# A change to a kernel

A Trainium2 kernel in Tile. Each change is traced through the code before it is run; then its result is given, and at the end why.

## The inputs

From the reference program:

~~~python
D_MODEL = 1024
BATCH = 1
SEQ = 512
DEPTH = 1
DEC_BATCH = 1
DEC_SEQ = 1024
PAST_LEN = 128
N_FOURIER_GROUPS = 4
FOURIER_GROUP_DIM = 128
FOURIER_WIDTH = N_FOURIER_GROUPS * FOURIER_GROUP_DIM
N_RET_HEADS = 8
RET_QK_DIM = 64
RET_V_DIM = 128
RET_QK_WIDTH = N_RET_HEADS * RET_QK_DIM
RET_V_WIDTH = N_RET_HEADS * RET_V_DIM
CHUNK = 128
ROPE_THETA = 10000.0
D_FF = 2816
CONV_WIDTH = 3
NORM_EPS = 1e-6
GN_EPS = 1e-5
IN_SPLITS = [FOURIER_WIDTH, RET_QK_WIDTH, RET_QK_WIDTH, RET_V_WIDTH, RET_V_WIDTH, D_MODEL, D_MODEL]
IN_WIDTH = sum(IN_SPLITS)
kernel_name = "hybrid_fnet_retention_convglu_encoder"
_drawn_inputs = setup_inputs
def setup_inputs(seed: int = 0) -> dict:
    key = jax.random.key(seed)
    ks = jax.random.split(key, 16)
    f32 = jnp.float32
    gamma0 = 1.0 - 2.0 ** (-5.0 - np.arange(N_RET_HEADS, dtype=np.float32))
    logit0 = jnp.asarray(np.log(gamma0 / (1.0 - gamma0)).astype(np.float32))
    decay_logit = logit0[None, None, :] + 0.05 * jax.random.normal(ks[7], (DEPTH, 2, N_RET_HEADS), f32)
    return {
        "x_prompt": jax.random.normal(ks[0], (BATCH, SEQ, D_MODEL), f32),
        "x_sample": jax.random.normal(ks[1], (DEC_BATCH, DEC_SEQ, D_MODEL), f32),
        "norm1_g": 1.0 + 0.02 * jax.random.normal(ks[2], (DEPTH, D_MODEL), f32),
        "w_in": jax.random.normal(ks[3], (DEPTH, D_MODEL, IN_WIDTH), f32) * D_MODEL ** -0.5,
        "w_four_proj": jax.random.normal(ks[4], (DEPTH, FOURIER_WIDTH, D_MODEL), f32) * FOURIER_WIDTH ** -0.5,
        "w_ret_proj": jax.random.normal(ks[5], (DEPTH, RET_V_WIDTH, D_MODEL), f32) * RET_V_WIDTH ** -0.5,
        "w_out": jax.random.normal(ks[6], (DEPTH, D_MODEL, D_MODEL), f32) * D_MODEL ** -0.5,
        "ret_decay_logit": decay_logit,
        "norm2_g": 1.0 + 0.02 * jax.random.normal(ks[8], (DEPTH, D_MODEL), f32),
        "w_up": jax.random.normal(ks[9], (DEPTH, D_MODEL, 2 * D_FF), f32) * D_MODEL ** -0.5,
        "conv_w": jax.random.normal(ks[10], (DEPTH, CONV_WIDTH, D_FF), f32) * CONV_WIDTH ** -0.5,
        "conv_b": 0.01 * jax.random.normal(ks[11], (DEPTH, D_FF), f32),
        "w_down": jax.random.normal(ks[12], (DEPTH, D_FF, D_MODEL), f32) * D_FF ** -0.5,
        "final_norm_g": 1.0 + 0.02 * jax.random.normal(ks[13], (D_MODEL,), f32),
    }
def setup_inputs(seed=0):
    import zlib
    import numpy as np
    out = dict(_drawn_inputs(seed))
    spreads = {}
    factors = {'norm1_g': 3.409, 'norm2_g': 4.077, 'conv_b': 23.395, 'final_norm_g': 7.509}
    for name, (base, spread) in spreads.items():
        noise = np.random.default_rng([zlib.crc32(name.encode()), seed]).standard_normal(out[name].shape)
        drawn = base * np.exp(spread * noise) if base else spread * noise
        out[name] = __import__('jax').numpy.asarray(drawn.astype(out[name].dtype))
    for name, factor in factors.items():
        out[name] = (out[name] * factor).astype(out[name].dtype)
    return out
~~~

## The kernel

This version passes the check below.

~~~python
from contextlib import ExitStack
import numpy as np
import concourse.bass as bass
from concourse import mybir
F32 = mybir.dt.float32
F32R = mybir.dt.float32r
AF = mybir.ActivationFunctionType
ALU = mybir.AluOpType
PSUM = bass.MemoryType.PSUM
DRAM = bass.MemoryType.DRAM
P = 128
KD = 8
TC = 512
FF = 22
HEADS = 8
EPS = 1e-6
GN_EPS = 1e-5
LOG2E = 1.4426950408889634
SEQS = ((0, 4, 0, 1), (4, 8, 1, 2))
SL_F, SL_GA, SL_GRET, SL_QKV, SL_GB = 0, 4, 12, 20, 36
SL_RP, SL_WO, SL_UP, SL_DN = 44, 52, 60, 104
N_SLABS = 126
C_ID, C_CS, C_POS, C_SEL, C_END = 0, 128, 256, 260, 388
R_A1, R_A2, R_COS, R_SIN, R_END = 0, 128, 256, 512, 1024
V_G1, V_G2, V_GF, V_CW, V_CB, V_DL, V_END = 0, 8, 16, 24, 90, 112, 128
def emit(ctx, tc, x, wsl, wfour, tab, cst, rcst, vec, out):
    nc = tc.nc
    const = ctx.enter_context(tc.tile_pool(name="const", bufs=1))
    dram = ctx.enter_context(tc.tile_pool(name="spill", bufs=1, space=DRAM))
    upool = ctx.enter_context(tc.tile_pool(name="u", bufs=24))
    psp = ctx.enter_context(tc.tile_pool(name="ps", bufs=8, space=PSUM))
    def bank(cols=512):
        t = psp.tile([P, 512], F32, name="bank", tag="bank")
        return t if cols == 512 else t[:, :cols]
    cs = const.tile([P, C_END], F32, name="cs")
    vc = const.tile([P, V_END], F32, name="vc")
    ones = const.tile([P, 1], F32, name="ones")
    nc.gpsimd.memset(ones, 1.0)
    mhalf = const.tile([P, 8], F32, name="mhalf")
    nc.gpsimd.memset(mhalf, -0.5)
    two = const.tile([P, 1], F32, name="two")
    nc.gpsimd.memset(two, 2.0)
    ident = cs[:, C_ID:C_ID + P]
    nc.sync.dma_start(vc, vec)
    def spill(name):
        return dram.tile([P, TC], F32, name=name, tag=name)
    ma_d = [[spill(f"ma{n}_{t}") for t in range(3)] for n in range(KD)]
    sb_d = [[spill(f"sb{n}_{t}") for t in range(3)] for n in range(KD)]
    og_d = [[spill(f"og{n}_{t}") for t in range(3)] for n in range(KD)]
    x2_d = [[spill(f"xx{n}_{t}") for t in range(3)] for n in range(KD)]
    def utile(kind, dtype=F32R):
        return upool.tile([P, TC], dtype, name=kind, tag=kind)
    def split(h, l, src):
        nc.scalar.copy(h, src)
        nc.vector.tensor_tensor(l, src, h.bitcast(F32), op=ALU.subtract)
    state = {}
    def tmp(name):
        pool, tag, bufs = state["tmp"]
        return pool.tile([P, TC], F32, name=name, tag=tag, bufs=bufs)
    def slab(src, cols=1024):
        pool = state["w"]
        r = pool.tile([P, 1032], F32, name="wr", tag="wr", bufs=2)
        l = pool.tile([P, 1032], F32R, name="wl", tag="wl", bufs=state["nw"])
        h = pool.tile([P, 1032], F32R, name="wh", tag="wh", bufs=state["nw"])
        nc.sync.dma_start(r[:, :cols], src)
        split(h[:, :cols], l[:, :cols], r[:, :cols])
        return h, l
    def wslab(i):
        return slab(wsl[i])
    def mm3(o, lh, ll, rh, rl, first, last):
        nc.tensor.matmul(o, lh, rh, start=first, stop=False)
        nc.tensor.matmul(o, ll, rh, start=False, stop=False)
        nc.tensor.matmul(o, lh, rl, start=False, stop=last)
    def proj_steps(ps, w, act):
        for k in range(KD):
            c = slice(k * P, (k + 1) * P)
            mm3(ps, w[0][:, c], w[1][:, c], act[0][k], act[1][k], k == 0, k == KD - 1)
            if k in (2, 5):
                yield
    def proj(w, act):
        ps = bank()
        for _ in proj_steps(ps, w, act):
            pass
        return ps
    def rstd_cols(acc):
        ps = bank(4)
        for c in range(4):
            nc.tensor.matmul(ps[:, c:c + 1], acc[:, c * P:(c + 1) * P], ones, start=True, stop=True)
        v = const.tile([P, 4], F32, name="nv", tag="nv", bufs=1)
        r = const.tile([P, 4], F32, name="nr", tag="nr", bufs=9)
        nc.vector.tensor_scalar(v, ps, 1.0 / 1024.0, EPS, op0=ALU.mult, op1=ALU.add)
        nc.gpsimd.tensor_tensor(r, v, mhalf[:, 0:4], op=ALU.pow)
        return r
    def rstd_rows(r):
        ps = bank()
        for c in range(4):
            nc.tensor.matmul(ps[:, c * P:(c + 1) * P], r[:, c:c + 1].broadcast_to([P, P]), ident,
                             start=True, stop=True)
        return ps
    class SumSq:
        def __init__(self, first=None):
            self.acc, self.first = None, first
        def add(self, src):
            sq = self.first if self.acc is None and self.first is not None else tmp("sq")
            nc.scalar.activation(sq, src, AF.Square)
            if self.acc is None:
                self.acc = sq
            else:
                nc.vector.tensor_tensor(self.acc, self.acc, sq, op=ALU.add)
    bctx = ExitStack()
    rc = bctx.enter_context(tc.tile_pool(name="rc", bufs=1, reuse_waits="tile"))
    state.update(w=bctx.enter_context(tc.tile_pool(name="wB", bufs=1, reuse_waits="tile")), nw=5)
    fctx = ExitStack()
    pqp = fctx.enter_context(tc.tile_pool(name="pq", bufs=1, side="right", reuse_waits="tile"))
    f1ctx = ExitStack()
    fp = f1ctx.enter_context(tc.tile_pool(name="f1", bufs=13, side="right", reuse_waits="tile"))
    state["tmp"] = fp, "f2", 13
    u = [None] * 3
    rcol, rrow = [None] * 3, [None] * 3
    class Prep:
        def __init__(self, t):
            self.t = t
            self.ss = SumSq(rc.tile([P, R_END], F32, name="rs", tag="rs")[:, :TC] if t == 0 else None)
            self.xs = []
            u[t] = ([], [])
        def load(self, k):
            xs = tmp("xs") if self.t == 2 else utile(("uh", "ul")[self.t], F32)
            nc.sync.dma_start(xs, x[self.t, k])
            g = vc[:, V_G1 + k:V_G1 + k + 1]
            h, l = utile("uh"), utile("ul")
            nc.scalar.activation(h, xs, AF.Identity, scale=g)
            nc.vector.scalar_tensor_tensor(l, xs, g, h.bitcast(F32), op0=ALU.mult, op1=ALU.subtract)
            u[self.t][0].append(h)
            u[self.t][1].append(l)
            self.xs.append(xs)
        def square(self):
            self.ss.add(self.xs.pop(0))
        def both(self):
            for k in range(KD):
                self.load(k)
                self.square()
        def cols(self):
            rcol[self.t] = rstd_cols(self.ss.acc)
        def rows(self):
            ps = rstd_rows(rcol[self.t])
            rrow[self.t] = rc.tile([P, TC], F32, name=f"rrow{self.t}")
            nc.scalar.copy(rrow[self.t], ps)
    def f_slab(pr, kk):
        return wslab(SL_F + 2 * pr + kk)
    def f_mm(ps, g, t, k):
        c = slice((k % 4) * 256 + g % 2 * P, (k % 4) * 256 + (g % 2 + 1) * P)
        w = wf[g // 2][k // 4]
        mm3(ps, w[0][:, c], w[1][:, c], u[t][0][k], u[t][1][k], k == 0, k == KD - 1)
    ft = {}
    def f_evac(t, g, ps):
        ft[t, g] = fp.tile([P, TC], F32, name="ft", tag="f2")
        nc.scalar.copy(ft[t, g], ps)
    def f_proj(t, g):
        ps = bank()
        for k in range(KD):
            f_mm(ps, g, t, k)
        f_evac(t, g, ps)
    pq = {}
    z64 = [[fp.tile([P, n, 4], F32R, name=f"z64{i}{n}", bufs=1) for i in range(2)] for _, n, _, _ in SEQS]
    def channel_dft(si, pr):
        c0, ncs, t0, nt = SEQS[si]
        zt = []
        for c2 in range(ncs // 2):
            ps = bank()
            zh = fp.tile([P, 512], F32R, name="zh", tag="f2")
            zl = fp.tile([P, 512], F32R, name="zl", tag="f2")
            for j in range(2):
                c = 2 * c2 + j
                b = slice(j * 256, (j + 1) * 256)
                o = ps[:, b].rearrange("p (q g j) -> p q g j", q=2, g=2)
                for gi in range(2):
                    src = ft[t0 + c // 4, 2 * pr + gi]
                    nc.tensor.matmul(o[:, :, gi], src[:, (c % 4) * P:(c % 4 + 1) * P],
                                     cs[:, C_CS:C_CS + P], start=True, stop=True)
                r = rcol[t0 + c // 4][:, c % 4:c % 4 + 1]
                nc.scalar.activation(zh[:, b], ps[:, b], AF.Identity, scale=r)
                nc.vector.scalar_tensor_tensor(zl[:, b], ps[:, b], r, zh.bitcast(F32)[:, b],
                                               op0=ALU.mult, op1=ALU.subtract)
            for z, zz in ((zh, z64[si][0]), (zl, z64[si][1])):
                nc.vector.tensor_copy(zz[:, 2 * c2:2 * c2 + 2, 2 * pr:2 * pr + 2],
                                      z.bitcast(F32).rearrange("p (c q x) -> p c q x", c=2, q=2)[:, :, 1, 0:128:64])
            zt.append((zh, zl))
        return zt
    def sequence_dft(si, zts):
        c0, ncs, t0, nt = SEQS[si]
        spans = nt
        acc = {pr: [[bank(258) for _ in range(spans)] for _ in range(2)] for pr in zts}
        acc64 = [bank(258) for _ in range(spans)] if 1 in zts else []
        per = 4 // (2 * spans)
        for c in range(ncs):
            if c % per == 0:
                th, tl = slab(tab[si * 2 + c // per], 1032)
            b = (c % 2) * 256
            for pr, zt in zts.items():
                zh, zl = zt[c // 2]
                for q in range(2):
                    for s in range(spans):
                        col = ((c % per) * 2 * spans + q * spans + s) * 258
                        m = slice(b + q * P, b + (q + 1) * P)
                        args = (th[:, col:col + 258], tl[:, col:col + 258], c == 0, c == ncs - 1)
                        mm3(acc[pr][q][s], zh[:, m], zl[:, m], *args)
                        if q == 0 and pr == 1:
                            mm3(acc64[s][0:4], z64[si][0][:, c], z64[si][1][:, c], *args)
        w = spans * 258
        for pr in zts:
            for q in range(2):
                h = pqp.tile([P, w], F32R, name=f"pq{si}{pr}{q}h")
                l = pqp.tile([P, w], F32R, name=f"pq{si}{pr}{q}l")
                for s in range(spans):
                    m = slice(s * 258, (s + 1) * 258)
                    split(h[:, m], l[:, m], acc[pr][q][s])
                pq[si, pr, q] = h, l
        if not acc64:
            return
        m64 = fp.tile([P, 516], F32, name="m64", tag="m64", bufs=1)
        n64 = pqp.tile([P, w], F32R, name=f"n64{si}")
        for s in range(spans):
            nc.scalar.copy(m64[0:4, s * 258:(s + 1) * 258], acc64[s][0:4])
        for s in range(spans):
            m = slice(s * 258, (s + 1) * 258)
            ps = bank(258)
            nc.tensor.matmul(ps, cs[0:4, C_SEL:C_SEL + P], m64[0:4, m], start=True, stop=True)
            nc.scalar.copy(n64[:, m], ps)
            nc.vector.tensor_tensor(n64[32:64, m], ps[32:64], n64.bitcast(F32)[32:64, m], op=ALU.subtract)
        pq[si, 64] = n64
    preps = [Prep(0)]
    preps[0].load(0)
    wf = [[f_slab(0, 0)], [f_slab(1, 0)]]
    for k in range(1, KD):
        preps[0].load(k)
    for pr in range(2):
        wf[pr].append(f_slab(pr, 1))
    for k in range(KD):
        preps[0].square()
    nc.sync.dma_start(cs, cst)
    fps = [bank() for _ in range(4)]
    for k in range(KD):
        for g in range(4):
            f_mm(fps[g], g, 0, k)
    preps[0].cols()
    for g in range(4):
        f_evac(0, g, fps[g])
    preps.append(Prep(1))
    preps[1].both()
    f_proj(1, 0)
    z00 = channel_dft(0, 0)
    f_proj(1, 1)
    z01 = channel_dft(0, 1)
    preps[1].cols()
    preps.append(Prep(2))
    preps[2].both()
    sequence_dft(0, {0: z00, 1: z01})
    f_proj(2, 0)
    f_proj(2, 1)
    preps[2].cols()
    rs = rc.tile([P, R_END], F32, name="rs", tag="rs")
    nc.sync.dma_start(rs, rcst)
    def small(name, cols=16):
        return rc.tile([P, cols], F32, name=name)
    dl = vc[:, V_DL:V_DL + 16]
    a = const.tile([P, 16], F32, name="nv", tag="nv", bufs=1)
    e, z, z2, pl, l2 = (small(n) for n in ("de", "dz", "dz2", "dp", "dl2"))
    nc.vector.scalar_tensor_tensor(a, dl, -1.0, dl, op0=ALU.mult, op1=ALU.max)
    nc.vector.tensor_scalar(a, a, -LOG2E, None, op0=ALU.mult)
    nc.gpsimd.tensor_tensor(e, two.broadcast_to([P, 16]), a, op=ALU.pow)
    nc.vector.tensor_scalar(z, e, 2.0, None, op0=ALU.add)
    nc.vector.reciprocal(z2, z)
    nc.vector.tensor_tensor(z, e, z2, op=ALU.mult)
    nc.vector.tensor_tensor(z2, z, z, op=ALU.mult)
    nc.vector.tensor_scalar(pl, z2, 2.0 / 19.0, None, op0=ALU.mult)
    for m in (17, 15, 13, 11, 9, 7, 5, 3):
        nc.vector.scalar_tensor_tensor(pl, pl, 2.0 / m, z2, op0=ALU.add, op1=ALU.mult)
    nc.vector.scalar_tensor_tensor(pl, pl, 2.0, z, op0=ALU.add, op1=ALU.mult)
    nc.vector.tensor_scalar(z, dl, 0.0, None, op0=ALU.min)
    nc.vector.tensor_tensor(z, z, pl, op=ALU.subtract)
    nc.vector.tensor_scalar(l2, z, LOG2E, None, op0=ALU.mult)
    ex = rc.tile([P, 2, 2, 8], F32, name="ex")
    for which in range(2):
        for d in range(2):
            col = C_POS + 2 * which + d
            nc.vector.tensor_scalar(ex[:, which, d], l2[:, 8 * d:8 * d + 8], cs[:, col:col + 1], None, op0=ALU.mult)
    qk_dec = rc.tile([P, 2, 2, 8], F32, name="qk_dec")
    nc.gpsimd.tensor_tensor(qk_dec.rearrange("p a b c -> p (a b c)"), two.broadcast_to([P, 32]),
                            ex.rearrange("p a b c -> p (a b c)"), op=ALU.pow)
    nc.vector.tensor_scalar(qk_dec[:, 0], qk_dec[:, 0], 0.125, None, op0=ALU.mult)
    gx = small("gx", 8)
    nc.vector.tensor_scalar(gx[0:64], l2[0:64, 0:8], 128.0, None, op0=ALU.mult)
    nc.vector.tensor_scalar(gx[64:128], l2[64:128, 8:16], 128.0, None, op0=ALU.mult)
    g128 = small("g128", 8)
    nc.gpsimd.tensor_tensor(g128, two.broadcast_to([P, 8]), gx, op=ALU.pow)
    decD, decT = {}, {}
    def decay_d(hp):
        D = rc.tile([P, 2, P], F32, name="D", tag="D", bufs=4)
        for i in range(2):
            h = 2 * hp + i
            nc.vector.tensor_scalar(D[:, i], rs[:, R_A1:R_A1 + P], l2[:, h:h + 1], None, op0=ALU.mult)
            nc.vector.scalar_tensor_tensor(D[:, i], rs[:, R_A2:R_A2 + P], l2[:, 8 + h:9 + h], D[:, i],
                                           op0=ALU.mult, op1=ALU.add)
        D = D.rearrange("p h n -> p (h n)")
        decD[hp] = D
        for q in range(4):
            m = slice(64 * q, 64 * (q + 1))
            nc.gpsimd.tensor_tensor(D[:, m], two.broadcast_to([P, 64]), D[:, m], op=ALU.pow)
    def decay_t(hp):
        TD = rc.tile([P, 2, P], F32, name="TD", tag="TD", bufs=2)
        ps = bank(256)
        for i in range(2):
            h = 2 * hp + i
            nc.vector.tensor_copy(TD[:, i].rearrange("p (d j) -> p d j", d=2),
                                  qk_dec[:, 0, :, h].unsqueeze(2).broadcast_to([P, 2, 64]))
            nc.tensor.transpose(ps[:, i * P:(i + 1) * P], TD[:, i], ident)
        decT[hp] = TD.rearrange("p h n -> p (h n)")
        nc.vector.tensor_copy(decT[hp], ps)
    for hp in range(4):
        decay_d(hp)
    z10 = channel_dft(1, 0)
    for g in (2, 3):
        for t in (1, 2):
            f_proj(t, g)
    sequence_dft(1, {0: z10})
    sequence_dft(1, {1: channel_dft(1, 1)})
    for q in preps:
        q.rows()
    f1ctx.close()
    def gate(pool, tag, ps, t):
        sg = pool.tile([P, TC], F32, name="sg", tag=tag)
        nc.vector.tensor_tensor(sg, ps, rrow[t], op=ALU.mult)
        nc.scalar.activation(sg, sg, AF.Sigmoid)
        return sg
    f2ctx = ExitStack()
    f2 = f2ctx.enter_context(tc.tile_pool(name="f2", bufs=2, side="right", reuse_waits="tile"))
    for n in range(KD):
        wp = state["w"]
        ra = wp.tile([P, 1032], F32, name="wr", tag="wr", bufs=2)
        rb = f2.tile([P, 512], F32, name="rb", tag="rb")
        wl = wp.tile([P, 1032], F32R, name="wl", tag="wl", bufs=state["nw"])
        wh = wp.tile([P, 1032], F32R, name="wh", tag="wh", bufs=state["nw"])
        nc.sync.dma_start(ra[:, :640], wfour[n, :, 0:640])
        nc.sync.dma_start(rb[:, :512], wfour[n, :, 640:1152])
        nc.vector.tensor_tensor(ra[:, 0:256], ra[:, 0:256], rb[:, 0:256], op=ALU.add)
        nc.vector.tensor_tensor(ra[:, 256:512], ra[:, 256:512], rb[:, 256:512], op=ALU.subtract)
        split(wh[:, :640], wl[:, :640], ra[:, :640])
        nc.vector.tensor_copy(wh[64:96, 512:640], wl[64:96, 512:640])
        br = f2.tile([P, 3 * TC], F32, name="br", tag="br")
        for si, (c0, ncs, t0, nt) in enumerate(SEQS):
            S = nt * TC
            b = br[:, t0 * TC:t0 * TC + S]
            for s in range(nt):
                m = slice(s * 258, (s + 1) * 258)
                pe, po = bank(258), bank(258)
                for q, ps in ((0, pe), (1, po)):
                    for pr in range(2):
                        c = slice((2 * q + pr) * P, (2 * q + pr + 1) * P)
                        h, l = pq[si, pr, q]
                        mm3(ps, wh[:, c], wl[:, c], h[:, m], l[:, m], pr == 0, q == 1 and pr == 1)
                    if q == 0:
                        nc.tensor.matmul(ps, wh[:, 512:640], pq[si, 64][:, m], start=False, stop=True)
                ob = f2.tile([P, 258], F32, name="ob", tag="ob")
                nc.scalar.copy(ob, po)
                lo = s * 258
                hi = min(lo + 258, S // 2 + 1)
                nc.vector.tensor_tensor(b[:, lo:hi], pe[:, :hi - lo], ob[:, :hi - lo], op=ALU.add)
                rl, rh = max(lo, 1), min(hi, S // 2)
                nc.vector.tensor_tensor(b[:, S - rl:S - rh:-1], pe[:, rl - lo:rh - lo], ob[:, rl - lo:rh - lo],
                                        op=ALU.subtract)
        wga = wslab(SL_GA + n)
        for t in range(3):
            sg = gate(f2, "sga", proj(wga, u[t]), t)
            nc.vector.tensor_tensor(sg, sg, br[:, t * TC:(t + 1) * TC], op=ALU.mult)
            nc.sync.dma_start(ma_d[n][t], sg)
    f2ctx.close()
    fctx.close()
    sides = []
    def drive(main):
        for _ in main:
            for sd in list(sides):
                if next(sd, sides) is sides:
                    sides.remove(sd)
    rctx = ExitStack()
    rp = rctx.enter_context(tc.tile_pool(name="ret", bufs=2, side="right", reuse_waits="tile"))
    qbds = []
    for i in range(2):
        qbd = rp.tile([P, 2, P], F32, name=f"qbd{i}", tag=f"qbd{i}", bufs=1)
        nc.gpsimd.memset(qbd, 0.0)
        qbds.append(qbd)
    turn = [0]
    class Seq:
        def __init__(self, hp, si):
            self.hp, self.si = hp, si
            self.S, self.qd, self.os = {}, {}, {}
            self.st = None
        def s_tile(self, c):
            if c not in self.S:
                self.S[c] = rp.tile([P, 256], F32, name="S", tag="S", bufs=8)
            return self.S[c]
    def ret_chunk(sq, c, ps):
        hp = sq.hp
        c0, ncs, t0, nt = SEQS[sq.si]
        S = sq.S
        pr = rp.tile([P, 512], F32, name="pr", tag="pr")
        nc.scalar.activation(pr, ps, AF.Identity, scale=rcol[t0 + c // 4][:, c % 4:c % 4 + 1])
        v = pr[:, 256:512]
        t1 = rp.tile([P, 4, 2, 32], F32, name="t1", tag="t1")
        t2 = rp.tile([P, 4, 2, 32], F32, name="t2", tag="t2", bufs=1)
        cos = rs[:, R_COS + 32 * c:R_COS + 32 * (c + 1)]
        sin = rs[:, R_SIN + 64 * c:R_SIN + 64 * (c + 1)].rearrange("p (s j) -> p s j", s=2)
        nc.vector.tensor_tensor(t1.rearrange("p a s j -> p (a s) j"),
                                pr[:, 0:256].rearrange("p (a j) -> p a j", j=32),
                                cos.unsqueeze(1).broadcast_to([P, 8, 32]), op=ALU.mult)
        nc.vector.tensor_tensor(t2, pr[:, 0:256].rearrange("p (a s j) -> p a s j", s=2, j=32)[:, :, ::-1, :],
                                sin.unsqueeze(1).broadcast_to([P, 4, 2, 32]), op=ALU.mult)
        r = rp.tile([P, 384], F32, name="r", tag="r")
        t1f, t2f = (q.rearrange("p a s j -> p a (s j)") for q in (t1, t2))
        nc.vector.tensor_tensor(r[:, 0:256].rearrange("p (h d j) -> p h d j", h=2, d=2),
                                t1f[:, 0:2].unsqueeze(2).broadcast_to([P, 2, 2, 64]),
                                t2f[:, 0:2].unsqueeze(2).broadcast_to([P, 2, 2, 64]), op=ALU.add)
        rk = r[:, 256:384].rearrange("p (h j) -> p h j", h=2)
        nc.vector.tensor_tensor(rk, t1f[:, 2:4], t2f[:, 2:4], op=ALU.add)
        kd = rp.tile([P, 2, 2, 64], F32, name="kd", tag="kd")
        nc.gpsimd.tensor_tensor(kd, rk.unsqueeze(2).broadcast_to([P, 2, 2, 64]),
                                qk_dec[:, 1, :, 2 * hp:2 * hp + 2].rearrange("p d h -> p h d")
                                .unsqueeze(3).broadcast_to([P, 2, 2, 64]), op=ALU.mult)
        yield
        yield
        tp = bank(384)
        for i in (2, 0, 1):
            nc.tensor.transpose(tp[:, i * P:(i + 1) * P], r[:, i * P:(i + 1) * P], ident)
        kT = rp.tile([P, P], F32, name="kT", tag="kT")
        nc.scalar.copy(kT, tp[:, 256:384])
        qbd = qbds[turn[0] % 2]
        turn[0] += 1
        nc.scalar.copy(qbd[0:64, 0], tp[0:64, 0:P])
        nc.vector.tensor_copy(qbd[64:128, 1], tp[64:128, P:2 * P])
        qd = sq.qd[c] = rp.tile([P, 256], F32, name="qd", tag="qd", bufs=9)
        nc.vector.tensor_tensor(qd, tp[:, 0:256], decT[hp], op=ALU.mult)
        yield
        sp = bank(256)
        nc.tensor.matmul(sp, kT, qbd.rearrange("p h n -> p (h n)"), start=True, stop=True)
        sT = rp.tile([P, 256], F32, name="sT", tag="sT")
        nc.vector.scalar_tensor_tensor(sT, sp, 0.125, decD[hp], op0=ALU.mult, op1=ALU.mult)
        yield
        kvp = bank()
        for i in range(2):
            m = slice(i * P, (i + 1) * P)
            nc.tensor.matmul(kvp[:, 256 + i * P:256 + (i + 1) * P], kd[:, i].rearrange("p d j -> p (d j)"),
                             v[:, m], start=True, stop=True)
        for i in range(2):
            m = slice(i * P, (i + 1) * P)
            nc.tensor.matmul(kvp[:, m], sT[:, m], v[:, m], start=True, stop=True)
        if c == 0:
            nc.gpsimd.memset(sq.s_tile(0)[0:64], 0.0)
        if c + 1 < ncs:
            nxt = sq.s_tile(c + 1)
            if c == 0:
                nc.scalar.copy(nxt[0:64], kvp[0:64, 256:512])
            else:
                for i in range(2):
                    m = slice(i * P, (i + 1) * P)
                    nc.vector.scalar_tensor_tensor(nxt[0:64, m], S[c][0:64, m],
                                                   g128[0:64, 2 * hp + i:2 * hp + i + 1],
                                                   kvp[0:64, 256 + i * P:256 + (i + 1) * P],
                                                   op0=ALU.mult, op1=ALU.add)
        else:
            nc.gpsimd.memset(S[c][64:128], 0.0)
        if c > 0:
            nc.scalar.copy(S[c - 1][64:128], kvp[64:128, 256:512])
        sq.os[c] = rp.tile([P, 256], F32, name="o", tag="o", bufs=12)
        nc.scalar.copy(sq.os[c], kvp[:, 0:256])
        if c == ncs - 1:
            sides.append(ret_states(sq))
    def ret_states(sq):
        hp = sq.hp
        c0, ncs, t0, nt = SEQS[sq.si]
        S, qd, os = sq.S, sq.qd, sq.os
        for c in range(ncs - 2, 0, -1):
            for i in range(2):
                m = slice(i * P, (i + 1) * P)
                nc.vector.scalar_tensor_tensor(S[c - 1][64:128, m], S[c][64:128, m],
                                               g128[64:128, 2 * hp + i:2 * hp + i + 1],
                                               S[c - 1][64:128, m], op0=ALU.mult, op1=ALU.add)
        yield
        for q in range(nt):
            st = rp.tile([P, 4, 2, 6], F32, name="st", tag="st")
            mv = rp.tile([P, 4, 2, 2], F32, name="mv", tag="mv")
            rr = rp.tile([P, 8], F32, name="rr", tag="rr")
            for j in range(3, -1, -1) if q == 0 and nt == 1 else range(4):
                c = 4 * q + j
                ps = bank(256)
                for i in range(2):
                    m = slice(i * P, (i + 1) * P)
                    nc.tensor.matmul(ps[:, m], qd[c][:, m], S[c][:, m], start=True, stop=True)
                nc.vector.tensor_tensor(os[c], ps, os[c], op=ALU.add)
                for i in range(2):
                    nc.vector.bn_stats(st[:, j, i], os[c][:, i * P:(i + 1) * P])
                    nc.vector.bn_aggr(mv[:, j, i], st[:, j, i])
                yield
            nc.vector.tensor_scalar(rr, mv.rearrange("p j i s -> p (j i) s")[:, :, 1], GN_EPS, None, op0=ALU.add)
            nc.gpsimd.tensor_tensor(rr, rr, mhalf, op=ALU.pow)
            yield
            yield
            for j in range(4):
                c = 4 * q + j
                for i in range(2):
                    m = slice(i * P, (i + 1) * P)
                    nc.vector.tensor_scalar(os[c][:, m], os[c][:, m], mv[:, j, i, 0:1],
                                            rr[:, 2 * j + i:2 * j + i + 1], op0=ALU.subtract, op1=ALU.mult)
            yield
    def ret_store(sq, q, i, sg):
        t = SEQS[sq.si][2] + q
        ps = bank()
        for j in range(4):
            nc.tensor.transpose(ps[:, j * P:(j + 1) * P], sq.os[4 * q + j][:, i * P:(i + 1) * P], ident)
        nc.vector.tensor_tensor(sg, ps, sg, op=ALU.mult)
        nc.sync.dma_start(og_d[2 * sq.hp + i][t], sg)
    def ret_stores(todo):
        for args in todo:
            ret_store(*args)
            yield
    def ret_main():
        for hp in range(4):
            wq = [wslab(SL_QKV + 4 * hp + i) for i in range(4)]
            seqs = []
            for si in range(2):
                c0, ncs, t0, nt = SEQS[si]
                sq = Seq(hp, si)
                seqs.append(sq)
                for c in range(ncs):
                    t = t0 + c // 4
                    tok = slice((c % 4) * P, (c % 4 + 1) * P)
                    ps = bank()
                    for k in range(KD):
                        col = slice((k % 2) * 512, (k % 2 + 1) * 512)
                        wh, wl = (w[:, col] for w in wq[k // 2])
                        mm3(ps, u[t][0][k][:, tok], u[t][1][k][:, tok], wh, wl, k == 0, k == KD - 1)
                        if k in (2, 5):
                            yield
                    sides.append(ret_chunk(sq, c, ps))
                    yield
            wg = [wslab(SL_GRET + 2 * hp + i) for i in range(2)]
            todo = []
            for t in range(3):
                for i in range(2):
                    ps = bank()
                    for _ in proj_steps(ps, wg[i], u[t]):
                        yield
                    g = rp.tile([P, TC], F32, name="g", tag="g")
                    sg = rp.tile([P, TC], F32, name="sg", tag="sg", bufs=4)
                    nc.vector.tensor_tensor(g, ps, rrow[t], op=ALU.mult)
                    nc.scalar.activation(sg, g, AF.Sigmoid)
                    nc.gpsimd.tensor_tensor(sg, g, sg, op=ALU.mult)
                    todo.append((seqs[0], 0, i, sg) if t == 0 else (seqs[1], t - 1, i, sg))
                    yield
                if t == 0 and hp < 3:
                    decay_t(hp + 1)
                if t == 0:
                    sides.append(ret_stores(todo))
                    todo = []
            sides.append(ret_stores(todo))
    def gb_main(ns, pool, tag):
        for n in ns:
            wgb = wslab(SL_GB + n)
            for t in range(3):
                ps = bank()
                for _ in proj_steps(ps, wgb, u[t]):
                    yield
                sg = gate(pool, tag, ps, t)
                nc.sync.dma_start(sb_d[n][t], sg)
                yield
    decay_t(0)
    drive(ret_main())
    drive(gb_main(range(5), rp, "g"))
    while sides:
        drive([0])
    rctx.close()
    cctx = ExitStack()
    cp = cctx.enter_context(tc.tile_pool(name="mrg", bufs=5, side="right", reuse_waits="tile"))
    def og_split(t):
        gh, gl = [], []
        for k in range(KD):
            o = cp.tile([P, TC], F32, name="og", tag="st")
            l = cp.tile([P, TC], F32R, name="gl", tag="gl", bufs=KD)
            h = cp.tile([P, TC], F32R, name="gh", tag="gh", bufs=KD)
            nc.sync.dma_start(o, og_d[k][t])
            split(h, l, o)
            gh.append(h)
            gl.append(l)
        return gh, gl
    drive(gb_main(range(5, 6), cp, "st"))
    og = og_split(0)
    drive(gb_main(range(6, 8), cp, "st"))
    bctx.close()
    state.update(w=ctx.enter_context(tc.tile_pool(name="wC", bufs=1, reuse_waits="tile")), nw=4)
    state["tmp"] = state["w"], "nt", 4
    mp = cctx.enter_context(tc.tile_pool(name="mh", bufs=KD, side="right", reuse_waits="tile"))
    u2 = [None] * 3
    def norm2(t, xs, ss):
        r = rstd_cols(ss.acc)
        yield
        ps = rstd_rows(r)
        u2[t] = ([], [])
        for k in range(KD):
            s = tmp("xn")
            nc.vector.scalar_tensor_tensor(s, xs[k], vc[:, V_G2 + k:V_G2 + k + 1], ps, op0=ALU.mult, op1=ALU.mult)
            xs[k] = None
            h, l = utile("uh"), utile("ul")
            u2[t][0].append(h)
            u2[t][1].append(l)
            split(h, l, s)
    pend = None
    for t in range(3):
        mh, ml = [], []
        for n in range(KD):
            w = wslab(SL_RP + n)
            ps = proj(w, og)
            l = mp.tile([P, TC], F32R, name="ml", tag="ml")
            h = mp.tile([P, TC], F32R, name="mh", tag="mh")
            sb = cp.tile([P, TC], F32, name="sb", tag="st")
            ma = cp.tile([P, TC], F32, name="ma", tag="st")
            nc.sync.dma_start(sb, sb_d[n][t])
            nc.sync.dma_start(ma, ma_d[n][t])
            nc.vector.tensor_tensor(sb, ps, sb, op=ALU.mult)
            nc.gpsimd.tensor_tensor(sb, sb, ma, op=ALU.add)
            split(h, l, sb)
            mh.append(h)
            ml.append(l)
            if pend:
                if next(pend, 0) == 0:
                    pend = None
        if t < 2:
            og = og_split(t + 1)
        ss = SumSq()
        xs = []
        for n in range(KD):
            w = wslab(SL_WO + n)
            ps = proj(w, (mh, ml))
            xr = utile("uh", F32)
            nc.sync.dma_start(xr, x[t, n])
            nc.vector.tensor_tensor(xr, ps, xr, op=ALU.add)
            nc.sync.dma_start(x2_d[n][t], xr)
            ss.add(xr)
            xs.append(xr)
        pend = norm2(t, xs, ss)
    groups = ((0,), (1, 2))
    ys = {}
    pool = {}
    def up(gi, j):
        dp = pool["d"]
        ts = groups[gi]
        n = len(ts) * TC
        w = wslab(SL_UP + 2 * j)
        hc = dp.tile([P, 2 * TC], F32, name="hc", tag="hc", bufs=2)
        cw = [vc[:, V_CW + 3 * j + i:V_CW + 3 * j + i + 1] for i in range(3)]
        hps = []
        for i, t in enumerate(ts):
            ps = proj(w, u2[t])
            nc.scalar.activation(hc[:, i * TC:(i + 1) * TC], ps, AF.Identity,
                                 bias=vc[:, V_CB + j:V_CB + j + 1], scale=cw[1])
            hps.append(ps)
        for i, ps in enumerate(hps):
            o = i * TC
            e = min(o + TC + 1, n)
            s = hc[:, o + 1:e]
            nc.vector.scalar_tensor_tensor(s, ps[:, :e - o - 1], cw[0], s, op0=ALU.mult, op1=ALU.add)
            b = max(o - 1, 0)
            s = hc[:, b:o + TC - 1]
            nc.vector.scalar_tensor_tensor(s, ps[:, b + 1 - o:TC], cw[2], s, op0=ALU.mult, op1=ALU.add)
        nc.scalar.activation(hc[:, :n], hc[:, :n], AF.Gelu)
        w = wslab(SL_UP + 2 * j + 1)
        al = dp.tile([P, 2 * TC], F32R, name="al", tag="al", bufs=3)
        ah = dp.tile([P, 2 * TC], F32R, name="ah", tag="ah", bufs=3)
        for i, t in enumerate(ts):
            ps = proj(w, u2[t])
            m = slice(i * TC, (i + 1) * TC)
            nc.vector.tensor_tensor(hc[:, m], ps, hc[:, m], op=ALU.mult)
        split(ah[:, :n], al[:, :n], hc[:, :n])
        return ah, al
    def final(t, ss):
        r = rstd_cols(ss.acc)
        yield
        ps = rstd_rows(r)
        rr = pool["d"].tile([P, 2 * TC], F32, name="hc", tag="hc", bufs=2)[:, :TC]
        nc.scalar.copy(rr, ps)
        for n in range(KD):
            y = ys[t, n]
            if t < 2 or n > 4:
                nc.gpsimd.tensor_tensor(y, y, rr, op=ALU.mult)
            else:
                nc.vector.tensor_tensor(y, y, ps, op=ALU.mult)
            nc.sync.dma_start(out[t, n], y)
    late = []
    def tick():
        for it in list(late):
            if next(it, late) is late:
                late.remove(it)
    def down(gi, b, acts):
        dp = pool["d"]
        ts = groups[gi]
        ws = [wslab(SL_DN + 2 * b + i) for i in range(2)]
        last = b == FF // 2 - 1
        for i, t in enumerate(ts):
            m = slice(i * TC, (i + 1) * TC)
            ss = SumSq()
            for n in range(KD):
                c = slice(n * P, (n + 1) * P)
                ps = bank()
                for q in range(2):
                    mm3(ps, ws[q][0][:, c], ws[q][1][:, c], acts[q][0][:, m], acts[q][1][:, m], q == 0, q == 1)
                if b == 0:
                    y = dp.tile([P, TC], F32, name="y", tag="y", bufs=16)
                    ys[t, n] = y
                    x2 = tmp("x2")
                    nc.sync.dma_start(x2, x2_d[n][t])
                    nc.vector.tensor_tensor(y, ps, x2, op=ALU.add)
                else:
                    y = ys[t, n]
                    nc.vector.tensor_tensor(y, ps, y, op=ALU.add)
                if last:
                    ss.add(y)
                    nc.scalar.activation(y, y, AF.Identity, scale=vc[:, V_GF + n:V_GF + n + 1])
                if n % 2:
                    tick()
            if last:
                late.append(final(t, ss))
    todo = None
    for gi in range(2):
        for b in range(FF // 2):
            if gi == 0 and b == 0:
                late.append(pend)
                w0 = None
                cctx.close()
                pool["d"] = ctx.enter_context(tc.tile_pool(name="ffn", bufs=5, side="right", reuse_waits="tile"))
            acts = [up(gi, 2 * b)]
            tick()
            if todo:
                down(*todo)
            acts.append(up(gi, 2 * b + 1))
            todo = (gi, b, acts)
    down(*todo)
    while late:
        tick()
def _layout(inputs):
    f = lambda a: np.ascontiguousarray(a, dtype=np.float32)
    xs = np.concatenate([np.asarray(inputs["x_prompt"])[0], np.asarray(inputs["x_sample"])[0]], axis=0)
    x = f(xs.reshape(3, TC, KD, P).transpose(0, 2, 3, 1))
    def cols(w, n):
        return w[:, n * P:(n + 1) * P].reshape(KD, P, P).transpose(1, 0, 2).reshape(P, 1024)
    w_in = np.asarray(inputs["w_in"])[0]
    w_up = np.asarray(inputs["w_up"])[0]
    w_dn = np.asarray(inputs["w_down"])[0]
    w_rp = np.asarray(inputs["w_ret_proj"])[0]
    w_o = np.asarray(inputs["w_out"])[0]
    w_f = np.asarray(inputs["w_four_proj"])[0]
    sl = []
    for pr in range(2):
        sl += list(w_in[:, pr * 256:(pr + 1) * 256].reshape(2, 4, P, 256).transpose(0, 2, 1, 3).reshape(2, P, 1024))
    sl += [cols(w_in[:, 3584:4608], n) for n in range(8)]
    sl += [cols(w_in[:, 2560:3584], n) for n in range(8)]
    for hp in range(4):
        g = np.concatenate([w_in[:, 512 + hp * 128:512 + (hp + 1) * 128],
                            w_in[:, 1024 + hp * 128:1024 + (hp + 1) * 128],
                            w_in[:, 1536 + hp * 256:1536 + (hp + 1) * 256]], axis=1)
        g = g.reshape(4, 2, P, 512).transpose(0, 2, 1, 3).reshape(4, P, 1024)
        sl += list(g)
    sl += [cols(w_in[:, 4608:5632], n) for n in range(8)]
    sl += [cols(w_rp, n) for n in range(8)]
    sl += [cols(w_o, n) for n in range(8)]
    for j in range(FF):
        sl += [cols(w_up, j), cols(w_up, FF + j)]
    sl += [w_dn[j * P:(j + 1) * P] for j in range(FF)]
    wsl = f(np.stack(sl))
    w3 = w_f.reshape(4, 128, 1024)
    z = np.zeros((1, 1024), np.float32)
    rows = np.zeros((P, 1152 // P, 1024), np.float32)
    for pr in range(2):
        for gi in range(2):
            w = w3[2 * pr + gi]
            m = slice(gi * 64, gi * 64 + 64)
            up_, dn_ = w[0:64], np.concatenate([z, w[127:64:-1]])
            rows[m, pr] = up_
            rows[m, 5 + pr] = dn_
            rows[m, 2 + pr] = dn_
            rows[m, 7 + pr] = np.concatenate([z, w[1:64]])
    for g in range(4):
        for r in (0, 32, 64):
            rows[r + g, 4] = w3[g, 64]
    wfour = f(rows.reshape(P, 9, KD, P).transpose(2, 0, 1, 3).reshape(KD, P, 1152))
    tab = []
    for S, spans in ((512, 1), (1024, 2)):
        s = np.arange(spans * 258, dtype=np.int64)
        t = np.arange(S, dtype=np.int64)
        ang = 2.0 * np.pi * ((t[:, None] * s[None, :]) % S) / S
        both = np.concatenate([np.cos(ang), np.sin(ang)], axis=1) / np.sqrt(S * 128.0)
        per = 2 // spans
        both = both.reshape(S // (P * per), per, P, spans * 516).transpose(0, 2, 1, 3)
        tab.append(both.reshape(-1, P, 1032))
    tab = f(np.concatenate(tab))
    cst = np.zeros((P, C_END), np.float32)
    cst[:, C_ID:C_ID + P] = np.eye(P)
    i = np.arange(P)
    ang = 2.0 * np.pi * ((i[:, None] * i[None, :]) % P) / P
    cst[:, C_CS:C_CS + 65] = np.cos(ang[:, 0:65])
    cst[:, C_CS + 65:C_CS + P] = np.sin(ang[:, 1:64])
    cst[:, C_POS:C_POS + 4] = np.stack([i + 1, 128 - i, 127 - i, i], axis=1)
    for g in range(4):
        for r in (0, 32, 64):
            cst[g, C_SEL + r + g] = 1.0
    rcst = np.zeros((P, R_END), np.float32)
    d = i[None, :] - i[:, None]
    rcst[:, R_A1:R_A1 + P] = np.maximum(d, 0)
    rcst[:, R_A2:R_A2 + P] = np.maximum(-d, 0)
    inv = (10000.0 ** (-np.arange(0, 64, 2, dtype=np.float32) / np.float32(64))).astype(np.float32)
    ang = (np.arange(1024, dtype=np.float32)[:, None] * inv[None, :]).astype(np.float32).astype(np.float64)
    ang = ang.reshape(8, P, 32).transpose(1, 0, 2)
    rcst[:, R_COS:R_COS + 256] = np.cos(ang).reshape(P, 256)
    rcst[:, R_SIN:R_SIN + 512] = np.stack([-np.sin(ang), np.sin(ang)], axis=2).reshape(P, 512)
    vec = np.zeros((P, V_END), np.float32)
    vec[:, V_G1:V_G1 + 8] = np.asarray(inputs["norm1_g"])[0].reshape(8, P).T
    vec[:, V_G2:V_G2 + 8] = np.asarray(inputs["norm2_g"])[0].reshape(8, P).T
    vec[:, V_GF:V_GF + 8] = np.asarray(inputs["final_norm_g"]).reshape(8, P).T
    vec[:, V_CW:V_CW + 66] = np.asarray(inputs["conv_w"])[0].reshape(3, FF, P).transpose(2, 1, 0).reshape(P, 66)
    vec[:, V_CB:V_CB + FF] = np.asarray(inputs["conv_b"])[0].reshape(FF, P).T
    vec[:, V_DL:V_DL + 16] = np.asarray(inputs["ret_decay_logit"])[0].reshape(1, 16)
    return [("x", x), ("wsl", wsl), ("wfour", wfour), ("tab", tab), ("cst", f(cst)), ("rcst", f(rcst)),
            ("vec", f(vec))]
def kernel(**inputs):
    import concourse.bacc as _bacc
    import concourse.tile as _tile
    from concourse.bass_utils import run_bass_kernel_spmd as _run
    arrays = _layout(inputs)
    nc = _bacc.Bacc("TRN2", target_bir_lowering=False, num_devices=1, dynamic_dma_scratch_size=1024)
    args = [nc.dram_tensor(n, a.shape, F32, kind="ExternalInput").ap() for n, a in arrays]
    out = nc.dram_tensor("out", (3, KD, P, TC), F32, kind="ExternalOutput").ap()
    with _tile.TileContext(nc) as tc, ExitStack() as ctx:
        emit(ctx, tc, *args, out)
    r = _run(nc, [dict(arrays)], core_ids=[0])
    y = np.asarray(r.results[0]["out"]).transpose(0, 3, 1, 2).reshape(3 * TC, 1024)
    return np.ascontiguousarray(y[None, :TC]), np.ascontiguousarray(y[None, TC:])
~~~

## The check

Each version is built for the chip and then run in the instruction-level simulator with its race detector on. The run must end, and the outputs must be finite and agree with the reference within bounds. A version can fail by a data race, a semaphore race, a deadlock, NaN or inf, wrong values, a read of memory that it has not written, or a refusal by the build. The simulator fills memory that was never written with NaN and refuses most reads of bytes that still belong to an earlier tile. Tile gives a tile its slot at its first write; tiles of one tag take their slots in the order in which the code first writes them, while other ready work may be reordered; a deadlock over slots is found when the kernel is built. The race detector takes semaphore waits and drains, with what follows from them, as order. Queue order serves between TensorE's matmuls and transposes, except in the row-tile case below; on another engine it does not order a compute instruction's write after an earlier compute instruction's read, whatever the distance. It also counts as data races, when nothing orders them, two engines on one PSUM bank and 32-partition quadrant, reads included; two matmuls from different row tiles of one tiling mode into one bank and quadrant; and two Pool instructions in which different Q7 cores both read or both write the same 16 partitions, the cores being counted from each operand's start partition. A wait on an engine's compute instruction covers its earlier compute instructions. Most reads of SBUF or PSUM bytes last written under another tensor's name are refused, padding included.

## Change 1, to the kernel above

~~~diff
--- before.py
+++ after.py
@@ -123,22 +123,30 @@
             self.ss = SumSq(rc.tile([P, R_END], F32, name="rs", tag="rs")[:, :TC] if t == 0 else None)
             self.xs = []
             u[t] = ([], [])
-        def load(self, k):
-            xs = tmp("xs") if self.t == 2 else utile(("uh", "ul")[self.t], F32)
-            nc.sync.dma_start(xs, x[self.t, k])
+        def fetch(self):
+            k = len(self.xs)
+            if self.t == 1:
+                xs = tmp("xs")
+            else:
+                xs = pqp.tile([P, 516], F32, name="xs", tag=f"pq1{k // 4}{k // 2 % 2}{'hl'[k % 2]}")[:, :TC]
+            (nc.sync if self.t == 2 else nc.scalar).dma_start(xs, x[self.t, len(self.xs)])
+            self.xs.append(xs)
+        def scale(self):
+            k = len(u[self.t][0])
+            xs = self.xs[k]
             g = vc[:, V_G1 + k:V_G1 + k + 1]
             h, l = utile("uh"), utile("ul")
             nc.scalar.activation(h, xs, AF.Identity, scale=g)
             nc.vector.scalar_tensor_tensor(l, xs, g, h.bitcast(F32), op0=ALU.mult, op1=ALU.subtract)
             u[self.t][0].append(h)
             u[self.t][1].append(l)
-            self.xs.append(xs)
-        def square(self):
-            self.ss.add(self.xs.pop(0))
+        def square(self, k):
+            self.ss.add(self.xs[k])
+            self.xs[k] = None
         def both(self):
             for k in range(KD):
-                self.load(k)
-                self.square()
+                self.scale()
+                self.square(k)
         def cols(self):
             rcol[self.t] = rstd_cols(self.ss.acc)
         def rows(self):
@@ -206,11 +214,11 @@
                         mm3(acc[pr][q][s], zh[:, m], zl[:, m], *args)
                         if q == 0 and pr == 1:
                             mm3(acc64[s][0:4], z64[si][0][:, c], z64[si][1][:, c], *args)
+            yield
         w = spans * 258
         for pr in zts:
             for q in range(2):
-                h = pqp.tile([P, w], F32R, name=f"pq{si}{pr}{q}h")
-                l = pqp.tile([P, w], F32R, name=f"pq{si}{pr}{q}l")
+                h, l = (pqp.tile([P, w], F32R, name=f"pq{x}", tag=f"pq{si}{pr}{q}{x}") for x in "hl")
                 for s in range(spans):
                     m = slice(s * 258, (s + 1) * 258)
                     split(h[:, m], l[:, m], acc[pr][q][s])
@@ -228,16 +236,35 @@
             nc.scalar.copy(n64[:, m], ps)
             nc.vector.tensor_tensor(n64[32:64, m], ps[32:64], n64.bitcast(F32)[32:64, m], op=ALU.subtract)
         pq[si, 64] = n64
-    preps = [Prep(0)]
-    preps[0].load(0)
+    def gate(pool, tag, ps, t, bufs=None):
+        sg = pool.tile([P, TC], F32, name="sg", tag=tag, bufs=bufs)
+        nc.vector.tensor_tensor(sg, ps, rrow[t], op=ALU.mult)
+        nc.scalar.activation(sg, sg, AF.Sigmoid)
+        return sg
+    def gb_main(ns, pool, tag, bufs=None):
+        for n in ns:
+            wgb = wslab(SL_GB + n)
+            for t in range(3):
+                ps = bank()
+                for _ in proj_steps(ps, wgb, u[t]):
+                    yield
+                sg = gate(pool, tag, ps, t, bufs)
+                nc.sync.dma_start(sb_d[n][t], sg)
+                yield
+    preps = [Prep(t) for t in range(3)]
+    preps[0].fetch()
     wf = [[f_slab(0, 0)], [f_slab(1, 0)]]
     for k in range(1, KD):
-        preps[0].load(k)
+        preps[0].fetch()
     for pr in range(2):
         wf[pr].append(f_slab(pr, 1))
+    nc.sync.dma_start(cs, cst)
     for k in range(KD):
-        preps[0].square()
-    nc.sync.dma_start(cs, cst)
+        preps[1].fetch()
+    for k in range(KD):
+        preps[0].scale()
+    for k in range(KD):
+        preps[0].square(k)
     fps = [bank() for _ in range(4)]
     for k in range(KD):
         for g in range(4):
@@ -245,16 +272,16 @@
     preps[0].cols()
     for g in range(4):
         f_evac(0, g, fps[g])
-    preps.append(Prep(1))
     preps[1].both()
+    for k in range(KD):
+        preps[2].fetch()
     f_proj(1, 0)
     z00 = channel_dft(0, 0)
     f_proj(1, 1)
     z01 = channel_dft(0, 1)
     preps[1].cols()
-    preps.append(Prep(2))
     preps[2].both()
-    sequence_dft(0, {0: z00, 1: z01})
+    list(sequence_dft(0, {0: z00, 1: z01}))
     f_proj(2, 0)
     f_proj(2, 1)
     preps[2].cols()
@@ -319,19 +346,19 @@
     for hp in range(4):
         decay_d(hp)
     z10 = channel_dft(1, 0)
-    for g in (2, 3):
-        for t in (1, 2):
-            f_proj(t, g)
-    sequence_dft(1, {0: z10})
-    sequence_dft(1, {1: channel_dft(1, 1)})
+    todo = [(t, g) for g in (2, 3) for t in (1, 2)]
+    for i, _ in enumerate(sequence_dft(1, {0: z10})):
+        if i % 2 == 0 and todo:
+            f_proj(*todo.pop(0))
     for q in preps:
         q.rows()
+    z11 = channel_dft(1, 1)
+    fill = gb_main(range(1), fp, "f2", 13)
+    next(fill)
+    for _ in sequence_dft(1, {1: z11}):
+        next(fill, None)
+    list(fill)
     f1ctx.close()
-    def gate(pool, tag, ps, t):
-        sg = pool.tile([P, TC], F32, name="sg", tag=tag)
-        nc.vector.tensor_tensor(sg, ps, rrow[t], op=ALU.mult)
-        nc.scalar.activation(sg, sg, AF.Sigmoid)
-        return sg
     f2ctx = ExitStack()
     f2 = f2ctx.enter_context(tc.tile_pool(name="f2", bufs=2, side="right", reuse_waits="tile"))
     for n in range(KD):
@@ -561,19 +588,9 @@
                     sides.append(ret_stores(todo))
                     todo = []
             sides.append(ret_stores(todo))
-    def gb_main(ns, pool, tag):
-        for n in ns:
-            wgb = wslab(SL_GB + n)
-            for t in range(3):
-                ps = bank()
-                for _ in proj_steps(ps, wgb, u[t]):
-                    yield
-                sg = gate(pool, tag, ps, t)
-                nc.sync.dma_start(sb_d[n][t], sg)
-                yield
     decay_t(0)
     drive(ret_main())
-    drive(gb_main(range(5), rp, "g"))
+    drive(gb_main(range(1, 5), rp, "g"))
     while sides:
         drive([0])
     rctx.close()
~~~

### Trace

1. Hunks in order.
 - `Prep`: `load` becomes `fetch` plus `scale`. Raw x moves from `uh`/`ul` (t=0, t=1) and `f2` (t=2) to `pqp` tags `pq1...` (t=0, t=2) or `f2` (t=1), and `square` takes k.
 - `sequence_dft` becomes a generator with one `yield` per c. Its `pq` tiles get explicit tags.
 - `gate` and `gb_main` move up and gain `bufs`.
 - Start: three Preps at once, all fetches of t=0 and t=1 first, and the `cs` DMA earlier. `preps[2].fetch` follows `preps[1].both()`.
 - `list(sequence_dft(0, ...))` replaces the plain call.
 - Sequence 1: four `f_proj` calls are woven into the pr=0 pass, `rows()` comes before `channel_dft(1, 1)`, and gb slab 0 is woven into the pr=1 pass using `f2`.
 - The later call becomes `gb_main(range(1, 5), rp, "g")`.

2. List indexing. `fetch` takes `k = len(self.xs)` before the append, so k runs 0..7. The second `len(self.xs)` in the DMA is evaluated before the append, so it has the same value. `scale` takes `k = len(u[self.t][0])`, again 0..7. `square` stores None in place, so the list keeps its length. `both` scales k and then squares k, so `self.xs[k]` is still set when `scale` reads it. For t=0 all eight scales precede all eight squares. Each x element has a writer before its reader.

3. Tags of the borrowed slots. k=0 gives `pq100h`, k=1 `pq100l`, k=2 `pq101h`, k=3 `pq101l`, k=4 `pq110h`, k=7 `pq111l`. The `pq` tiles use `pq{si}{pr}{q}{x}`, so for si=1 these are the same eight tags, one slot each. Width is 516 floats for x and w=2*258=516 for pq, so slot size does not grow. Is a slot asked for while its holder still has later readers? The first holder, t=0, is last read in `preps[0].square(k)`, ahead of `preps[2].fetch()`. The second, t=2, is last read in `preps[2].both()`, ahead of sequence 1. No cycle follows. x is read only in `[:, :TC]`, which the DMA fills, and pq is fully written by two spans of 258. The generator expression unpacks exactly two tiles, h then l.

4. Tag `f2`, 13 slots, early part. The t=1 fetch takes 8. `preps[0].square` puts k=0 in `rs`, and k=1..7 use temporary squares, each freed by its add. `f_evac` adds 4, making 12. `preps[1].both` k=0 writes the persistent accumulator, making 13. Does the k=1 square then find a slot? x[0] of t=1 has its two scale reads and its Square read already issued, so its slot frees. No instruction that frees it lies behind the one that needs it. Later trips repeat that with x[k-1].

5. Tag `f2`, middle. After t=1: acc1 and four ft of t=0 make 5. `f_proj(1, 0)` makes 6 and `z00` adds 4 for 10, after which ft(0,0) and ft(0,1) go, leaving 8. `f_proj(1, 1)` makes 9 and `z01` makes 13, which fits exactly. ft(0,2) and ft(0,3) then go, and `preps[1].cols()` frees acc1, leaving 10. `preps[2].both()` adds an accumulator and one temporary for 12. Sequence 0 frees the eight z tiles.

6. Tag `f2`, sequence 1. Before `z10` there are four ft, since acc2 is gone after `preps[2].cols()`. z10 adds 8 for 12, and the ft go, leaving 8. The woven projections add four ft for 12. At `channel_dft(1, 1)` the z10 tiles have had their last matmul, so z11 8 plus ft 4 is 12. During the fill, z11 8 plus at most three `sg` is 11. `gate` passes `bufs=13`, agreeing with the pool's own count.

7. Are all four projections issued before `channel_dft(1, 1)` reads `ft[1,2]`, `ft[2,2]`, `ft[1,3]`, `ft[2,3]`? ncs is 8, so `enumerate` gives i=0..7 and even i gives 0, 2, 4, 6: four pops. All exist. With zts={0} `acc64` is empty and the generator returns after the pq splits, as plain iteration requires. The generator body after the last yield runs when the loop asks for a ninth item, so the splits are emitted.

8. Weight slots: `wl`/`wh` have 5. wf[0] is last read at `f_proj(2, 1)`. wf[1] holds two slots until `f_proj(2, 3)` at i=6. That leaves three for the table slabs, one per c (per = 4 // 4 = 1). In the fill pass the gb slab holds one, leaving four. A table slab is freed by its own c's matmuls, which depend on nothing later. `wr` keeps two slots, freed by `split`.

9. PSUM, 8 banks. pr=0 pass: 4 accumulators plus one for `f_proj`. pr=1 pass: fill holds 1 from its first `next`, accumulators take 4 and acc64 takes 2, making 7. The next fill bank is the eighth. Fill t=2 needs fill t=0's slot, freed by its `gate` multiply. Each group stays in its own bank, and by the Trainium skill's PSUM page a start clears only the bank and quadrants it writes, so the interleaved open groups do not clear each other. After the loop the `m64` path wants one more bank per span, while accumulators are freed by the splits. No knot.

10. Fill trips. `gb_main(range(1))` yields at k=2, at k=5 and after the store: 9 yields for three t. One `next` before plus eight in the loop is nine, and `list(fill)` finishes it. Its `gate` reads `rrow[t]`, written by `q.rows()` above. u[0], u[1] and u[2] are complete by then. It writes `sb_d[0][t]`; ranges 1..4, 5, and 6..7 cover the rest once each.

11. `f1ctx.close()` comes with the `sg` stores possibly in flight. The next right-side pool is opened with `reuse_waits="tile"`, and the stores are accessors of `sg`, so reuse waits for them.

12. `uh`/`ul`, 24 slots each: u now takes exactly 8 per t, 24, with no raw x among them. In the merge, xr comes after the last `gb_main`, so slots of u are free there as before.

13. Queues and early loads. The scalar-queue DMAs of t=0 and t=1 go into fresh slots, so they wait for no earlier holder of a slot. By the Trainium skill's DMA page ACT is a hardware descriptor queue for plain copies and completion is not FIFO; Tile waits on each tile's own DMA. `vc` is loaded first and `cs` is first used in `channel_dft`. `rs` as accumulator is read by `preps[0].cols()` before the `rcst` DMA takes its slot.

14. Retention tail: `ret_main` is unaltered, so the order of `ret_states` and `ret_stores` stays. The gb drive after it has 36 yields in place of 45, and `while sides: drive([0])` drains what is left before `rctx.close()`. The default `bufs=None` goes to `pool.tile` there and in the Fourier loop; how the builder reads an explicit None is not printed, and an optional argument makes the default likely.

15. Weighing. Arithmetic is the same values in another order of issue. The riskiest new access is the borrowed `pq1...` slot, closed by `preps[2].both()` standing before sequence 1's splits; the tightest count is `f2` at 13 of 13, closed by the frees in steps 4 and 5. The forecast is that the version passes, with small residue on `bufs=None` and slot tightness.

Verdict before the run: it passes the check (chance of passing: 90 in 100).

### Result

The version passed the check.

## Why change 1 passed

A near version deadlocked:

~~~text
DeadlockException: Deadlock detected!
Tile wh_700 (needed by I-702, InstTensorCopy from kernel.py::54) is waiting for a slot of tag 'wh' (without tag= or offset=, a tile's tag is its name) of pool 'wB' (bufs=5); all of that tag's slots are held by wh_192, wh_198, wh_218, wh_224, wh_664.
Tile wr_998 (needed by I-1001, InstDMACopy from kernel.py::65) is waiting for a slot of tag 'wr' (without tag= or offset=, a tile's tag is its name) of pool 'wB' (bufs=2); all of that tag's slots are held by wr_698, wr_953.
[cut]
~~~

From that version to this one:

~~~diff
--- before.py
+++ after.py
@@ -125,6 +125,10 @@
             u[t] = ([], [])
         def fetch(self):
-            xs = tmp("xs") if self.t == 2 else utile(("uh", "ul")[self.t], F32)
-            nc.scalar.dma_start(xs, x[self.t, len(self.xs)])
+            k = len(self.xs)
+            if self.t == 1:
+                xs = tmp("xs")
+            else:
+                xs = pqp.tile([P, 516], F32, name="xs", tag=f"pq1{k // 4}{k // 2 % 2}{'hl'[k % 2]}")[:, :TC]
+            (nc.sync if self.t == 2 else nc.scalar).dma_start(xs, x[self.t, len(self.xs)])
             self.xs.append(xs)
         def scale(self):
@@ -215,6 +219,5 @@
         for pr in zts:
             for q in range(2):
-                h = pqp.tile([P, w], F32R, name=f"pq{si}{pr}{q}h")
-                l = pqp.tile([P, w], F32R, name=f"pq{si}{pr}{q}l")
+                h, l = (pqp.tile([P, w], F32R, name=f"pq{x}", tag=f"pq{si}{pr}{q}{x}") for x in "hl")
                 for s in range(spans):
                     m = slice(s * 258, (s + 1) * 258)
~~~

The easiest break was the early `preps[2].fetch()`, placed before `f_proj(1, 0)`. At that point tag `f2` holds four `ft` tiles and the t=1 accumulator, 5 of 13. Before `preps[2].both()`, z00, z01 and two more `ft` tiles must still be written.

The near version fetched t=2 with `tmp("xs")`, which is also `f2`: 5 + 8 = 13. `f_proj(1, 0)`, z00, `f_proj(1, 1)` and z01 then first write ten more `f2` tiles, more than the slots that can free without a Square of t=2. The raw tiles free only after their Square, and the first Square writes a new `f2` tile that stands later in the code. The order of first writes within a tag, a rule of the stated check, closes the cycle.

The printed message names `wh` and `wr`, not `f2`, and is cut. It fits: four of the five `wh` slots are likely the `wf` slabs, still awaiting projections, and `wh_664` is likely the first table slab, held by a sequence transform that cannot run.

Here `pqp.tile([P, 516], ...)` takes t=2 out of `f2`. Its eight slots were t=0's, last read by `preps[0].square(k)`, and pass to the si=1 results through `tag=f"pq{si}{pr}{q}{x}"` after `preps[2].both()`. The t=1 raw tiles in `f2` are fetched early but consumed by `preps[1].both()`, before `f_proj(1, 0)` and the z tiles, so `f2` peaks at exactly 13 without a cycle.

On a chip. No chip run of this version is shown, and a pass in the simulator leaves that open.

The trace in hindsight. The forecast was right. Steps 3, 4 and 5 decided it: the borrowed `pq1...` slots and the count of `f2` to 13 of 13 with its frees. Step 8 left out sequence 0, where the `wf` slabs hold four of five `wh` slots and each table slab has only one; it still passes since each slab frees with its own matmuls. Step 14 guessed at an explicit `bufs=None` and step 11 rested on the unseen meaning of `reuse_waits="tile"`; the pass settles both for the build and the simulator.

To carry over. When loads are hoisted above other first writes of the same tag, add up the slots held there and check that, if what frees the hoisted tiles itself needs a slot of that tag later in code order, one is left for it by then.
